# A change to a kernel

A Trainium2 kernel in raw Bass. Each change is traced through the code before it is run; then its result is given, and at the end why.

## The inputs

From the reference program:

~~~python
D_MODEL = 1024
BATCH = 1
SEQ = 512
DEPTH = 1
MEM_LEN = 256
HG_HEADS = 4
HG_DK = 128
HG_DV = 128
HG_WIDTH = HG_HEADS * HG_DV
HG_CHUNK = 64
SG_GROUPS = 4
SG_DIM = 128
SG_WIDTH = SG_GROUPS * SG_DIM
SG_CHUNK = 128
MIX_WIDTH = HG_WIDTH + SG_WIDTH
IN_WIDTH = 4 * HG_WIDTH + 2 * SG_WIDTH
X_HEADS = 4
X_HEAD_DIM = D_MODEL // X_HEADS
D_FF = 2816
ALPHA = (2.0 * DEPTH) ** 0.25
BETA = (8.0 * DEPTH) ** -0.25
LN_EPS = 1e-5
GRID_W = 64
CTX_LEN = 256
D_BRANCH = D_MODEL // 2
NA_HEAD_DIM = 64
NA_HEADS = D_BRANCH // NA_HEAD_DIM
WIN_ROWS = 8
WIN_COLS = 16
Q_COLS = 16
BAND_COLS = min(Q_COLS + WIN_COLS, GRID_W)
SHORT_CONV_W = 3
CONF_CONV_W = 31
N_BRANCH = 3
EPS = 1e-6
NEG_INF = -1e30
A_Q = 0 * D_BRANCH
A_K = 1 * D_BRANCH
A_V = 2 * D_BRANCH
A_Z = 3 * D_BRANCH
B_B = 4 * D_BRANCH
B_C = 5 * D_BRANCH
B_V = 6 * D_BRANCH
B_Z = 7 * D_BRANCH
C_GLU = 8 * D_BRANCH
C_Z = 10 * D_BRANCH
GATES = 11 * D_BRANCH
D_IN = GATES + N_BRANCH * D_MODEL
_drawn_inputs = setup_inputs
def setup_inputs(seed=0):
    out = dict(first_inputs(seed))
    for name, value in second_inputs(seed + 1).items():
        if name != "x":
            out[name + "_2"] = value
    return out
def setup_inputs(seed=0):
    import zlib
    import numpy as np
    out = dict(_drawn_inputs(seed))
    spreads = {}
    factors = {'ln1_b': 3.6,
     'hg_norm_g': 3.753,
     'sg_ln_g': 5.224,
     'sg_ln_b': 8.0,
     'sg_b_s': 3.923,
     'ln2_b': 4.285,
     'mem_ln_g': 8.0,
     'mem_ln_b': 8.0,
     'ln3_b': 4.113,
     'ln4_b': 4.294,
     'ctx_2': 3.162,
     'q_norm_g_2': 8.0,
     'k_norm_g_2': 8.0,
     'rpb_2': 41.192,
     'conv_conf_b_2': 8.0,
     'ln_conf_g_2': 6.695,
     'ln_conf_b_2': 26.2}
    for name, (base, spread) in spreads.items():
        noise = np.random.default_rng([zlib.crc32(name.encode()), seed]).standard_normal(out[name].shape)
        drawn = base * np.exp(spread * noise) if base else spread * noise
        out[name] = __import__('jax').numpy.asarray(drawn.astype(out[name].dtype))
    for name, factor in factors.items():
        out[name] = (out[name] * factor).astype(out[name].dtype)
    return out
~~~

## The kernel

This version passes the check below. Parts that the changes do not touch are left out, as marked.

~~~python
from contextlib import ExitStack
import concourse.bass as bass
import numpy as np
from concourse import mybir
F32 = mybir.dt.float32
F32R = mybir.dt.float32r
I32 = mybir.dt.int32
ACT = mybir.ActivationFunctionType
ALU = mybir.AluOpType
AX = mybir.AxisListType.X
P = 128
T = 512
D = 1024
KD = D // P
TB = T // P
F_FF = 2816
KF = F_FF // P
M = 256
# ... lines 19 to 21 left out
KW = W5 // P
ALPHA = 2.0 ** 0.25
# ... lines 24 to 27 left out
HD = 64
ROWS, GRID = 8, 64
QC, BAND = 16, 32
NCB = GRID // QC
# ... lines 32 to 39 left out
RING = 4
SB = 8
S_FFN1 = 0
S_DOWN1 = S_FFN1 + 2 * KF
DOWN_STRIPS = 3
# ... lines 45 to 49 left out
S_CTXK = S_XQ + KD
S_XO = S_CTXK + KW
S_CTXV = S_XO + KD
S_FFN2 = S_CTXV + KW
S_DOWN2 = S_FFN2 + 2 * KF
# ... lines 55 to 62 left out
G_DOWN1 = G_FFN1 + 2 * KF
G_MIX = G_DOWN1 + KD
G_WOUT = G_MIX + 24
G_MEMK = G_WOUT + KD
ADA_STRIPS = 24
# ... lines 68 to 70 left out
G_PV = G_CTXK + KW
UNITS = 2 * XH
G_XO = G_PV + UNITS
G_CTXV = G_XO + KD
G_FFN2 = G_CTXV + MB
G_DOWN2 = G_FFN2 + 2 * KF
# ... lines 77 to 88 left out
class Nth:
    def __init__(self, base, per=0, i=0):
        assert per % RING == 0
        self.base, self.per, self.i = base, per, i
        self.slot = base % RING
        self.turn = base // RING + (per // RING) * i if per else base // RING
        self.n = base + per * i if per else base
    def plus(self, k):
        return Nth(self.base + k, self.per, self.i)
def ge(eng, sem, value):
    if not (isinstance(value, int) and value <= 0):
        eng.wait_ge(sem, value)
class Chain:
    def __init__(self, eng, sem):
        self.eng, self.sem, self.n, self.extra = eng, sem, 0, 0
# ... lines 104 to 113 left out
def hybrid_blocks(nc, stream, ada_in, cond_in, x_in, mem_in, ctx_in, cols_in, const_in, mask_in, rows_in, wst_in, band_in, rpb_in,
                  out):
    with ExitStack() as ctx:
        def sem(name):
            return ctx.enter_context(nc.semaphore(name))
# ... lines 119 to 121 left out
        aux = ctx.enter_context(nc.psum_tensor("aux", [P, 4, T], F32))
# ... lines 123 to 126 left out
        with ExitStack() as ph:
            cond_row = sb("cond_row", [P, 2, D], F32, ph)
            ada_prod = sb("ada_prod", [P, 2, D], F32, ph)
        a_hi = sb("a_hi", [P, KD, T], F32R)
        a_lo = sb("a_lo", [P, KD, T], F32R)
# ... lines 132 to 136 left out
        mean_d = sb("mean_d", [P, P])
        mean_w = sb("mean_w", [P, P])
# ... lines 139 to 145 left out
        zsum, rstd = work[:, 0], work[:, 1]
        sq = sb("sq", [P, 2, T])
        ctxk = sb("ctxk", [P, KW, M])
        ctxv = sb("ctxv", [P, MB, W5])
        ada_w = [ctxk[:].rearrange("p c t -> p (c t)"), ctxv[:].rearrange("p c t -> p (c t)")]
        def col(name, c=0, n=1):
            at, _ = COLS[name]
            return cols[:, at + c:at + c + n]
        with ExitStack() as ph:
            hid_hi = sb("hid_hi", [P, KF, T], F32R, ph)
            hid_lo = sb("hid_lo", [P, KF, T], F32R, ph)
# ... lines 157 to 174 left out
        with ExitStack() as ph:
            side = sb("side", [P, KD, M], F32, ph)
            side_hi = sb("side_hi", [P, KD, M], F32R, ph)
            side_lo = sb("side_lo", [P, KD, M], F32R, ph)
# ... lines 179 to 218 left out
        strip_done = sem("strip_done")
        proj_read = [sem(f"proj_read{b}") for b in range(RING)]
        in_cols, in_const, in_mask, in_mem, in_ctx, in_band = (
            sem(n) for n in ("in_cols", "in_const", "in_mask", "in_mem", "in_ctx", "in_band"))
        in_x = [sem(f"in_x{n}") for n in range(4)]
        const_set = sem("const_set")
        dve_step, act_step = sem("dve_step"), sem("act_step")
        x_hi, x_lo = sem("x_hi"), sem("x_lo")
        in_cond, cond_silu = sem("in_cond"), sem("cond_silu")
        hid_h, hid_l = sem("hid_h"), sem("hid_l")
# ... lines 229 to 234 stand in the diff
        lb_max, lb_exp = sem("lb_max"), sem("lb_exp")
        m_sig, m_f, m_k, m_lf, m_b, m_fresh, m_zero = (
            sem(n) for n in ("m_sig", "m_f", "m_k", "m_lf", "m_b", "m_fresh", "m_zero"))
        l_diff, l_exp, l_fac, l_mm, l_put = (
            sem(n) for n in ("l_diff", "l_exp", "l_fac", "l_mm", "l_put"))
        i_diff, i_expd, i_expb, i_ke, i_qe, i_tr, i_ket, i_kv, i_state, i_o, i_copy, i_osq, i_ms, i_std, i_on = (
            sem(n) for n in ("i_diff", "i_expd", "i_expb", "i_ke", "i_qe", "i_tr", "i_ket", "i_kv", "i_state", "i_o",
# ... lines 242 to 257 left out
        LN_EXP = "natural_log_exp_and_others"
        def inverse_root(chain, dst, src, eps):
            chain.link(nc.scalar.activation(dst, src, ACT.Ln, bias=eps_c[:, eps:eps + 1]))
            return nc.scalar.activation(dst, dst, ACT.Exp, scale=-0.5)
        def result(eng, st, g):
            eng.wait_ge(strip_done, st.n + 1)
            return proj[:, g.slot]
        def split_hi(act, st):
            if isinstance(st.n, int) and st.n >= STRIPS:
                return
            act.wait_ge(raw_in[st.slot], 16 * st.turn + 16)
            ge(act, strip_done, st.n - (RING - 1))
            nc.scalar.activation(w_hi[:, st.slot], raw[:, st.slot], ACT.Copy).then_inc(hi_ready, 1)
        def split_lo(dve, st):
            if isinstance(st.n, int) and st.n >= STRIPS:
                return
            dve.wait_ge(hi_ready, st.n + 1)
            nc.vector.tensor_tensor(w_lo[:, st.slot], raw[:, st.slot], w_hi[:, st.slot].bitcast(F32),
                                    ALU.subtract).then_inc(lo_ready, 1)
        def product(dst, wh, wl, xh, xl, start, stop, moving_weights=False):
# ... lines 278 to 282 left out
        def feature_strip(pe, st, g, xh, xl, first=0, blocks=SB, last=True, order=None, ready=None, n=T, blk0=0):
            pe.wait_ge(lo_ready, st.n + 1)
            if first == 0:
                ge(pe, proj_read[g.slot], g.turn)
            for j, k in enumerate(order or range(blocks)):
                if ready:
                    ready(k)
                at = (blk0 + k) * P
                mm = product(proj[:, g.slot, :n], w_hi[:, st.slot, at:at + P], w_lo[:, st.slot, at:at + P],
                             xh[:, first + k], xl[:, first + k], first == 0 and j == 0, last and j == blocks - 1)
            mm.then_inc(strip_done, 1)
        def strip_pair(pe, st, g, xh, xl, ready, order=None):
# ... lines 295 to 305 left out
        def token_strip(pe, st, q, groups, xh, xl, ready=None):
            pe.wait_ge(lo_ready, st.n + 1)
            for kk in range(2):
# ... lines 309 to 311 left out
                for t, g in enumerate(groups):
                    if k == 0:
                        ge(pe, proj_read[g.slot], g.turn)
                    mm = product(proj[:, g.slot], w_hi[:, st.slot, kk * W5:(kk + 1) * W5],
                                 w_lo[:, st.slot, kk * W5:(kk + 1) * W5], xh[:, k, t * P:(t + 1) * P],
# ... lines 317 to 352 stand in the diff
                pe.wait_ge(zsum_step, m.z0 + 1 + m.chunks)
                nc.tensor.matmul(aux[:, 0, :m.n], m.mean[:], zsum[:, :m.n], start=True, stop=True).then_inc(n_mean, 1)
                return
            pe.wait_ge(zsum_step, m.z0 + m.chunks)
            nc.tensor.matmul(aux[:, 0], m.mean[:], zsum, start=True, stop=False)
            g = m.groups[-1]
            pe.wait_ge(proj_read[g.slot], g.turn + 1)
            nc.tensor.matmul(aux[:, 0], m.mean[:], h[:, KD - 1], start=False, stop=True).then_inc(n_mean, 1)
        def pe_stats(pe, m):
            if m.summed:
                pe.wait_ge(n_acc, m.a0 + m.chunks - 1)
# ... lines 364 to 372 stand in the diff
                nc.vector.tensor_tensor(m.src[:, c], m.src[:, c], aux[:, 0, :m.n], ALU.subtract).then_inc(n_cent, 1)
        def act_squares(act, m, ready=None, shift=None, lo=0, hi=None):
            if lo == 0:
                nc.scalar.preload_act_table_set(LN_EXP)
            for c in range(lo, hi or m.chunks):
                if m.ck is None:
                    ready(c)
                else:
                    act.wait_ge(n_cent, 8 * m.ck + c + 1)
                if c >= 2 and m.summed:
                    act.wait_ge(n_acc, m.a0 + max(1, c - 2))
                elif c >= 2:
                    act.wait_ge(n_stat, m.t0 + c - 1)
                nc.scalar.activation(sq[:, c % 2, :m.n], m.src[:, c], ACT.Square,
                                     bias=shift(c) if shift else 0.0).then_inc(n_sq, 1)
        def act_std(act, m, chain):
            act.wait_ge(n_stat, m.t0 + (1 if m.summed else m.chunks))
            inverse_root(chain, rstd[:, :m.n], aux[:, 1, :m.n], m.eps).then_inc(n_std, 1)
        def dve_normalise(dve, m, lo=0, hi=None, before=None):
            if lo == 0:
                dve.wait_ge(n_std, m.k + 1)
            for c in range(lo, m.chunks + 1 if hi is None else hi):
# ... lines 395 to 402 stand in the diff
                                                   m.hi[:, c - 1].bitcast(F32), ALU.add,
                                                   ALU.subtract).then_inc(n_lo, 1)
        def act_hi(act, m, lo=0, hi=None):
            for c in range(lo, m.chunks if hi is None else hi):
                act.wait_ge(n_xn, m.c0 + c + 1)
                nc.scalar.activation(m.hi[:, c], m.dst[:, c], ACT.Identity, bias=m.shift(c)).then_inc(n_hi, 1)
        def pool_shift(pool, m):
            for c in range(m.chunks):
# ... lines 411 to 421 stand in the diff
                                        sq[:, c % 2, :m.n], ALU.add).then_inc(n_acc, 1)
        def pool_sum(pool, m, ready):
            ge(pool, n_mean, m.ck)
            nc.gpsimd.memset(zsum[:, :m.n], 0.0).then_inc(zsum_step, 1)
            for c in range(m.chunks):
                ready(c)
                pool.wait_ge(zsum_step, m.z0 + 1 + c)
                nc.gpsimd.tensor_tensor(zsum[:, :m.n], zsum[:, :m.n], m.src[:, c], ALU.add).then_inc(zsum_step, 1)
        def pool_residual_sum(pool, m, beside=None):
            ge(pool, n_mean, m.ck)
            nc.gpsimd.memset(zsum, 0.0).then_inc(zsum_step, 1)
            for c in range(KD - 1):
                g = m.groups[c]
                pool.wait_ge(proj_read[g.slot], g.turn + 1)
                pool.wait_ge(zsum_step, m.z0 + 1 + c)
                nc.gpsimd.tensor_tensor(zsum, zsum, h[:, c], ALU.add).then_inc(zsum_step, 1)
                if c == 1 and beside:
# ... lines 439 to 462 stand in the diff
                    strip_pair(pe, Nth(s0), Nth(g0), a_hi, a_lo, ready)
                for j in range(2 if first and pair else 0, 4):
                    feature_strip(pe, Nth(s0 + j, 4, i), Nth(g0 + j, 4, i), a_hi, a_lo,
                                  ready=ready if first and j == 0 else None)
# ... lines 467 to 481 stand in the diff
                    st, g = Nth(s0 + j, 4, i), Nth(g0 + j, 4, i)
                    split_hi(act, st.plus(3))
                    if j % 2 == 0:
                        res = result(act, st, g)
                        if not first:
                            act.wait_ge(proj_read[g.plus(1).slot], g.plus(1).turn)
                        nc.scalar.activation(sq[:, j // 2], res, ACT.Silu).then_inc(proj_read[g.slot], 1)
                    else:
                        act.wait_ge(proj_read[g.slot], g.turn + 1)
                        hc = hid_hi[:, bass.ds(2 * i + j // 2, 1)].rearrange("p a t -> p (a t)") if not first \
# ... lines 492 to 496 left out
        def dve_ffn(dve, s0, g0, hid0):
            def two(i, first):
                for j in range(4):
                    st, g = Nth(s0 + j, 4, i), Nth(g0 + j, 4, i)
                    split_lo(dve, st.plus(3))
                    if j % 2:
                        gate_g = Nth(g0 + j - 1, 4, i)
                        res = result(dve, st, g)
                        dve.wait_ge(proj_read[gate_g.slot], gate_g.turn + 1)
                        nc.vector.tensor_tensor(work[:, j // 2], sq[:, j // 2], res,
                                                ALU.mult).then_inc(proj_read[g.slot], 1)
                        dve.wait_ge(hid_h, hid0 + j // 2 + 1 + 2 * i)
                        a, b = (x[:, bass.ds(2 * i + j // 2, 1)].rearrange("p a t -> p (a t)") if not first
                                else x[:, j // 2] for x in (hid_lo, hid_hi))
                        nc.vector.tensor_tensor(a, work[:, j // 2], b.bitcast(F32), ALU.subtract).then_inc(hid_l, 1)
# ... lines 512 to 529 stand in the diff
                dve.wait_ge(cond_silu, 1)
            for c in range(2):
# ... lines 532 to 546 stand in the diff
                [P, 3 * KD, 2]), ALU.add).then_inc(ada_out, 1)
        def act_only_splits(act, s0, lo, hi):
            for n in range(lo, hi):
                split_hi(act, Nth(s0 + n + 3))
        def dve_only_splits(dve, s0, lo, hi):
            for n in range(lo, hi):
                split_lo(dve, Nth(s0 + n + 3))
# ... lines 554 to 599 left out
        def dve_put(dve, lev):
# ... lines 601 to 603 left out
            if lev < LEVELS - 1:
# ... lines 605 to 607 left out
                for b in range(2):
                    part = slice(HB * b, HB * (b + 1))
                    dst = score[part, :, :, part].rearrange("p c h (b two n) -> p (c h) b two n", two=2,
# ... lines 611 to 654 left out
        def pe_mix(pe):
            for i in range(24):
                st = Nth(S_MIX + i)
                if 8 <= i < 16:
                    g0 = G_MIX + (i // 4) * 4
# ... lines 660 to 709 left out
        def act_mix(act, chain):
# ... lines 711 to 717 left out
            for i in range(24):
                st, g = Nth(S_MIX + i), Nth(G_MIX + i)
                split_hi(act, st.plus(3))
                if i < 4:
                    res = result(act, st, g)
# ... lines 723 to 727 left out
                if 4 <= i < 8:
                    res = result(act, st, g)
# ... lines 730 to 751 left out
                if 16 <= i < 20:
                    res = result(act, st, g)
# ... lines 754 to 770 left out
                if i >= 20:
                    res = result(act, st, g)
# ... lines 773 to 778 left out
        def dve_mix(dve, chain):
# ... lines 780 to 784 left out
            def gating(gg):
# ... lines 786 to 788 left out
                dst = aux[:, gg].rearrange("p (c t) -> p c t", c=TB)
# ... lines 790 to 793 left out
            for i in range(24):
# ... lines 795 to 833 left out
                if i == 16:
                    for t in range(TB):
                        dve.wait_ge(proj_read[Nth(G_MIX + 12 + t).slot], Nth(G_MIX + 12 + t).turn + 1)
                        for gg in range(HH):
                            last = nc.vector.bn_stats(bnst[:, 4 * t + gg], sv[:, t, gg * P:(gg + 1) * P])
# ... lines 839 to 876 left out
            gating(3)
            mix_lo_of(6)
            mix_lo_of(7)
            split_lo(dve, Nth(S_WOUT + 3))
        def pool_mix(pool):
# ... lines 882 to 888 stand in the diff
            for dst, src in ((levmask[:].rearrange("p l t -> p (l t)"), mask_in[:, 0:LEVELS * 64]),
                             (idmask[:], mask_in[:, LEVELS * 64:]),
                             (wst[:].rearrange("p g t -> p (g t)"), wst_in),
                             (rows[:].rearrange("p a t -> p (a t)"), rows_in.partition_broadcast(P))):
                pool.dma_start(dst, src).then_inc(in_mask, 16)
# ... lines 894 to 937 left out
        def pe_attention(pe):
# ... lines 939 to 952 left out
            def turn(u):
# ... lines 954 to 981 left out
        def dve_attention(dve, chain):
# ... lines 983 to 992 left out
            def take(u):
                dve.wait_ge(a_hi_s, u + 1)
                hd, pr = u // 2, u % 2
                dst = (x[:, 2 * hd:2 * hd + 2, pr * M:(pr + 1) * M] for x in (a_lo, a_hi))
                lo, hi = dst
# ... lines 998 to 1073 left out
        def pe_ctxv(pe, lo, hi):
            for n in range(lo, hi):
                token_strip(pe, Nth(S_CTXV + n), n, [Nth(G_CTXV + t) for t in range(MB)], side_hi, side_lo)
# ... lines 1077 to 1088 left out
        def grid(x, rows, at, n, r0=0):
# ... lines 1090 to 1243 left out
        CONV_TAPS = {2: 5, 3: 5, 4: 4, 5: 2, 6: 3, 7: 4, 8: 4, 9: 4}
# ... lines 1245 to 1249 left out
        def dve_conv(dve, c, step, chain):
# ... lines 1251 to 1257 left out
            for tap in range(t0, t0 + CONV_TAPS[step]):
                src = glu[:, tap:tap + T]
# ... lines 1260 to 1267 left out
        def dve_na(dve, i, first, chain):
# ... lines 1269 to 1281 left out
            for j in range(NA_STRIPS):
# ... lines 1283 to 1314 left out
                if j == 10:
                    res = result(dve, st, g)
# ... lines 1317 to 1333 left out
                if j == 11:
                    dve.wait_ge(u_pv, UN + UN * i)
                    dst = chunk(y[:, 0], i).rearrange("p (r b q) -> p r b q", b=NCB, q=QC)
                    src = aux[:, 3].rearrange("p (b r q) -> p r b q", b=NCB, q=QC)
                    nc.vector.tensor_tensor(dst, src, nza[:].rearrange("p (r b q) -> p r b q", b=NCB, q=QC),
                                            ALU.mult).then_inc(na_ya, 1)
        def pool_na(pool, i, first):
            if not first:
                pool.wait_ge(u_max, UN * i)
            src = rpb_in[:, 2 * i:2 * i + 2] if first else rpb_in[:, bass.ds(2 * i, 2)]
# ... lines 1344 to 1357 left out
        def pe_merge(pe, i, first, fill=None):
# ... lines 1359 to 1379 left out
        def act_merge(act, i, first, fill=None):
# ... lines 1381 to 1395 left out
        def dve_merge(dve, i, first, chain, fill=None):
            link = chain.link
            for q in range(RING):
                n = RING * i + q
                for j in range(MERGE_STRIPS):
# ... lines 1401 to 1406 left out
                    for br in ((0, 1), (2,))[j - 3]:
# ... lines 1408 to 1410 left out
                        res = result(dve, st, gb)
# ... lines 1412 to 1423 left out
        def _(sp):
            def load(s, t, t_int):
                if t_int:
                    sp.wait_ge(lo_ready, RING * t + s - RING + 1)
                src = stream[RING * t + s] if isinstance(t, int) else \
# ... lines 1429 to 1437 left out
                    load(s, t, 1)
        @block.gpsimd
        def _(pool):
            for dst, value in ((ones_full, 1.0), (mean_d, 1.0 / D), (mean_w, 1.0 / W5), (mean_p, 1.0 / P)):
                nc.gpsimd.memset(dst[:], value).then_inc(const_set, 1)
# ... lines 1443 to 1449 stand in the diff
            pool.wait_ge(mix_lo, HH)
            pool.wait_ge(mix_lo_pool, HH)
            pool.dma_start(side[:], mem_in).then_inc(in_mem, 16)
            pool_sum(pool, MEMN, lambda c: pool.wait_ge(in_mem, 16) if c == 0 else None)
            pool_residual_sum(pool, LN2, beside=lambda: pool_squares(pool, MEMN))
            pool_shift(pool, LN2)
# ... lines 1456 to 1465 stand in the diff
            nc.gpsimd.memset(glu[:], 0.0).then_inc(b_edge, 1)
            pool.dma_start(band[:].rearrange("p k t -> p (k t)"), band_in).then_inc(in_band, 16)
            pool.wait_ge(in_band, 16)
            pool.wait_ge(ck_ready, 1)
            for t in range(MB):
                g = Nth(G_CTXV + t)
                pool.wait_ge(proj_read[g.slot], g.turn + 1)
# ... lines 1473 to 1477 left out
        def _(act):
# ... lines 1479 to 1484 left out
            for c in range(KD):
                act.wait_ge(in_x[c // 2], 16)
                nc.scalar.activation(a_hi[:, c], h[:, c], ACT.Copy).then_inc(x_hi, 1)
            split_hi(act, Nth(1))
            split_hi(act, Nth(2))
# ... lines 1490 to 1498 stand in the diff
                act_only_splits(act, S_WOUT, n + 1, n + 2)
                if n == 3:
                    act_squares(act, MEMN)
                if n == 5:
                    act_std(act, MEMN, chain)
# ... lines 1504 to 1513 left out
            for n in range(KD):
# ... lines 1515 to 1518 left out
                if n == 1:
                    act_squares(act, CTXN, ready=lambda c: act.wait_ge(in_ctx, 16), hi=4)
                if n == 2:
                    act_squares(act, CTXN, ready=lambda c: act.wait_ge(in_ctx, 16), lo=4)
                if n == 4:
                    act_std(act, CTXN, chain)
                if 4 <= n < 8:
# ... lines 1526 to 1542 stand in the diff
            act_na(act, 0, True, chain)
            with act.Fori(1, KW) as i:
                chain.enter(2, i - 1)
                act_na(act, i, False, chain)
                chain.leave(KW - 1)
            def split_y(b):
# ... lines 1549 to 1575 left out
        def _(dve):
# ... lines 1577 to 1585 left out
            for c in range(KD):
                dve.wait_ge(x_hi, c + 1)
                nc.vector.tensor_tensor(a_lo[:, c], h[:, c], a_hi[:, c].bitcast(F32), ALU.subtract).then_inc(x_lo, 1)
            split_lo(dve, Nth(1))
            split_lo(dve, Nth(2))
            dve.wait_ge(lb_exp, 1)
            link(nc.vector.tensor_tensor(lbv[:, 3], lbv[:, 1], lbv[:, 2], ALU.add))
            link(nc.vector.reciprocal(lbv[:, 6], lbv[:, 3]))
# ... lines 1594 to 1601 stand in the diff
            dve.wait_ge(n_raw, LN1.r0 + KD)
            for n in range(KD):
                st, g = wout_at(n)
                nc.vector.scalar_tensor_tensor(h[:, n], result(dve, st, g), 1.0 / ALPHA, h[:, n], ALU.mult,
                                               ALU.add).then_inc(proj_read[g.slot], 1)
                split_lo(dve, st.plus(4))
# ... lines 1608 to 1618 left out
            for which in range(2):
                nc.vector.scalar_tensor_tensor(mod_a[:, which], modv[:, KD:2 * KD, which], 1.0, col("norm_g", 0, KD),
                                               ALU.add, ALU.mult).then_inc(mod_ready, 1)
            dve_only_splits(dve, S_MEMK, 14, 16)
            for n in range(KD):
                split_lo(dve, Nth(S_XQ + n + 3))
                if n == 4:
                    dve.wait_ge(mod_ready, 2)
                if 4 <= n < 8:
# ... lines 1628 to 1641 stand in the diff
            with dve.Fori(1, KW) as i:
                chain.enter(NA_LINKS, i - 1)
                dve_na(dve, i, False, chain)
                chain.leave(KW - 1)
            def split_y(b):
                for k in range(KW):
# ... lines 1648 to 1662 left out
            for n in range(KD):
                st, g = Nth(S_WO + n), Nth(G_WO + n)
                split_lo(dve, st.plus(3))
                nc.vector.scalar_tensor_tensor(h[:, n], result(dve, st, g), modv[:, 2 * KD + n, 0:1], h[:, n],
                                               ALU.mult, ALU.add).then_inc(proj_read[g.slot], 1)
        @block.tensor
# ... lines 1669 to 1677 stand in the diff
            strip_pair(pe, *wout_at(0), mix_h, mix_l, mix_ready, order=MIX_ORDER)
            for n in range(2, KD):
                if n == 6:
                    pe_stats(pe, MEMN)
                feature_strip(pe, *wout_at(n), mix_h, mix_l)
                if n == 3:
# ... lines 1684 to 1689 left out
            for n in range(KD):
                feature_strip(pe, Nth(S_XQ + n), Nth(G_XQ + n), a_hi, a_lo,
                              ready=lo_ready_of(pe, LN2) if n == 0 else None)
                if n == 3:
                    pe_stats(pe, CTXN)
            pe_attention(pe)
            pe_ctxk_norm(pe)
# ... lines 1697 to 1713 stand in the diff
                pe_na(pe, i, False)
            pe_mean(pe, CONFN)
            pe_merge(pe, 0, True, [lambda: pe_stats(pe, CONFN), lambda: None, lambda: None])
            with pe.Fori(1, KD // RING) as i:
                pe_merge(pe, i, False)
            for n in range(KD):
# ... lines 1720 to 1726 left out
def down_strips(w):
    blocks = feature_major(w)
# ... lines 1729 to 1826 left out
~~~

## The check

Each version is built for the chip and then run in the instruction-level simulator with its race detector on. The run must end, and the outputs must be finite and agree with the reference within bounds. A version can fail by a data race, a semaphore race, a deadlock, NaN or inf, wrong values, a read of memory that it has not written, or a refusal by the build. The simulator fills memory that was never written with NaN and refuses most reads of bytes that still belong to an earlier tile.

## Change 1, to the kernel above

~~~diff
--- before.py
+++ after.py
@@ -229,6 +229,8 @@
         zsum_step, n_mean, n_cent, n_sq, n_acc, n_stat, n_std, n_xn, n_hi, n_raw, n_lo = (
             sem(n) for n in ("zsum_step", "n_mean", "n_cent", "n_sq", "n_acc", "n_stat", "n_std", "n_xn",
                              "n_hi", "n_raw", "n_lo"))
+        r_sum, r_mid, r_shift, r_sq, r_acc, r_mean, r_ms, r_var, r_cent = (
+            sem(n) for n in ("r_sum", "r_mid", "r_shift", "r_sq", "r_acc", "r_mean", "r_ms", "r_var", "r_cent"))
         ada_load = [sem(f"ada_load{n}") for n in range(2)]
         ada_step, ada_out = sem("ada_step"), sem("ada_out")
         mod_ready = sem("mod_ready")
@@ -317,36 +319,39 @@
                                  xl[:, k, t * P:(t + 1) * P], k == 0, k == KD - 1, moving_weights=True)
             mm.then_inc(strip_done, 1)
         class Norm:
-            def __init__(self, k, ck, n, chunks, src, dst, gain, shift, hi, lo, eps, mean, groups=None):
+            def __init__(self, k, ck, n, chunks, src, dst, gain, shift, hi, lo, eps, mean, groups=None,
+                         r=None):
                 self.k, self.ck, self.n, self.chunks, self.src, self.dst = k, ck, n, chunks, src, dst
                 self.gain, self.shift, self.hi, self.lo, self.eps, self.mean = gain, shift, hi, lo, eps, mean
                 self.c0 = 8 * k
+                self.r = r
+                self.q0 = {1: 0, 2: 8, 3: 16, 6: 24, 7: 32}.get(k)
                 self.summed = k in (1, 3)
                 self.a0 = {1: 0, 3: 7}.get(k)
-                self.t0 = (0, 8, 9, 17, 18, 26, 34, 42)[k]
+                self.t0 = {1: 0, 2: 1, 3: 9, 6: 10, 7: 18}.get(k)
                 self.h0 = {0: 0, 1: 8, 2: 16, 3: 24, 4: 32, 6: 40}.get(k)
                 self.r0 = {0: 0, 2: 8, 4: 16, 5: 24}.get(k)
-                self.z0 = (0, 8, 17, 25, 33, 41)[ck or 0]
+                self.z0 = (0, 9, 17)[ck or 0]
                 self.groups = groups
         def wout_at(n):
             return Nth(S_WOUT + n), Nth(G_WOUT + n)
         def groups_of(g0):
             return [Nth(g0 + c) for c in range(KD)]
-        LN1 = Norm(0, 0, T, KD, h, h, lambda c: col("ln1_g", c), lambda c: col("ln1_b", c), a_hi, a_lo, 0, mean_d,
-                   groups_of(G_DOWN1))
-        MEMN = Norm(1, 1, M, KD, side, side, lambda c: col("mem_g", c), lambda c: col("mem_b", c), side_hi, side_lo,
+        LN1 = Norm(0, None, T, KD, h, h, lambda c: col("ln1_g", c), lambda c: col("ln1_b", c), a_hi, a_lo, 0, mean_d,
+                   groups_of(G_DOWN1), 0)
+        MEMN = Norm(1, 0, M, KD, side, side, lambda c: col("mem_g", c), lambda c: col("mem_b", c), side_hi, side_lo,
                     1, mean_d)
-        LN2 = Norm(2, 2, T, KD, h, h, lambda c: col("ln2_g", c), lambda c: col("ln2_b", c), a_hi, a_lo, 0, mean_d,
+        LN2 = Norm(2, 1, T, KD, h, h, lambda c: col("ln2_g", c), lambda c: col("ln2_b", c), a_hi, a_lo, 0, mean_d,
                    [wout_at(c)[1] for c in range(KD)])
         CTXN = Norm(3, None, M, KD, side, side, lambda c: mod_a[:, 1, c:c + 1], lambda c: modv[:, c, 1:2],
                     side_hi, side_lo, 2, mean_d)
-        LN3 = Norm(4, 3, T, KD, h, h, lambda c: col("ln3_g", c), lambda c: col("ln3_b", c), a_hi, a_lo, 0, mean_d,
-                   groups_of(G_XO))
-        LN4 = Norm(5, 4, T, KD, h, h, lambda c: col("ln4_g", c), lambda c: col("ln4_b", c), None, None, 0, mean_d,
-                   groups_of(G_DOWN2))
+        LN3 = Norm(4, None, T, KD, h, h, lambda c: col("ln3_g", c), lambda c: col("ln3_b", c), a_hi, a_lo, 0, mean_d,
+                   groups_of(G_XO), 1)
+        LN4 = Norm(5, None, T, KD, h, h, lambda c: col("ln4_g", c), lambda c: col("ln4_b", c), None, None, 0, mean_d,
+                   groups_of(G_DOWN2), 2)
         MODN = Norm(6, None, T, KD, h, hm, lambda c: mod_a[:, 0, c:c + 1], lambda c: modv[:, c, 0:1], a_hi, a_lo, 2,
                     mean_d)
-        CONFN = Norm(7, 5, T, KW, y[:, 2], y[:, 2], lambda c: col("lnc_g", c), lambda c: col("lnc_b", c), None, None,
+        CONFN = Norm(7, 2, T, KW, y[:, 2], y[:, 2], lambda c: col("lnc_g", c), lambda c: col("lnc_b", c), None, None,
                      2, mean_w)
         def pe_mean(pe, m):
             if not m.groups:
@@ -364,9 +369,88 @@
                 nc.tensor.matmul(aux[:, 1, :m.n], m.mean[:], rstd[:, :m.n], start=True, stop=True).then_inc(n_stat, 1)
                 return
             for c in range(m.chunks):
-                pe.wait_ge(n_sq, m.c0 + c + 1)
+                pe.wait_ge(n_sq, m.q0 + c + 1)
                 nc.tensor.matmul(aux[:, 1, :m.n], m.mean[:], sq[:, c % 2, :m.n], start=(c == 0),
                                  stop=(c == m.chunks - 1)).then_inc(n_stat, 1)
+        def residual_done(eng, m, c):
+            eng.wait_ge(proj_read[m.groups[c].slot], m.groups[c].turn + 1)
+        def pool_running(pool, m):
+            for c in (1, 2, 3):
+                residual_done(pool, m, c)
+                if c == 1:
+                    residual_done(pool, m, 0)
+                else:
+                    pool.wait_ge(r_sum, 5 * m.r + c - 1)
+                nc.gpsimd.tensor_tensor(zsum, h[:, 0] if c == 1 else zsum, h[:, c], ALU.add).then_inc(r_sum, 1)
+            pool.wait_ge(r_mid, m.r + 1)
+            for c in (5, 6):
+                residual_done(pool, m, c)
+                if c == 5:
+                    pool.wait_ge(r_shift, 8 * m.r + 5)
+                else:
+                    pool.wait_ge(r_sum, 5 * m.r + 4)
+                nc.gpsimd.tensor_tensor(zsum, h[:, 4] if c == 5 else zsum, h[:, c], ALU.add).then_inc(r_sum, 1)
+        def pe_mid(pe, m):
+            pe.wait_ge(r_sum, 5 * m.r + 3)
+            ge(pe, r_shift, 8 * m.r)
+            nc.tensor.matmul(aux[:, 2], mean_w[:], zsum, start=True, stop=True).then_inc(r_mid, 1)
+        def pe_moments(pe, m, beside=None):
+            pe.wait_ge(r_sum, 5 * m.r + 5)
+            ge(pe, r_cent, 8 * m.r)
+            nc.tensor.matmul(aux[:, 0], mean_d[:], zsum, start=True, stop=False)
+            pe.wait_ge(r_acc, 6 * m.r + 6)
+            nc.tensor.matmul(aux[:, 1], mean_d[:], rstd, start=True, stop=False)
+            if beside:
+                beside()
+            residual_done(pe, m, KD - 1)
+            nc.tensor.matmul(aux[:, 0], mean_d[:], h[:, KD - 1], start=False, stop=True).then_inc(r_mean, 1)
+            pe.wait_ge(r_sq, 9 * m.r + KD)
+            nc.tensor.matmul(aux[:, 1], mean_d[:], sq[:, 1], start=False, stop=True).then_inc(r_ms, 1)
+        def dve_shift(dve, m):
+            dve.wait_ge(r_mid, m.r + 1)
+            for c in range(KD):
+                if c == 4:
+                    residual_done(dve, m, 4)
+                nc.vector.tensor_tensor(h[:, c], h[:, c], aux[:, 2], ALU.subtract).then_inc(r_shift, 1)
+        def act_square(act, m, c):
+            if c == 0:
+                nc.scalar.preload_act_table_set(LN_EXP)
+            if c <= 4:
+                act.wait_ge(r_shift, 8 * m.r + c + 1)
+            else:
+                residual_done(act, m, c)
+            if c >= 2:
+                act.wait_ge(r_acc, 6 * m.r + max(1, c - 2))
+            nc.scalar.activation(sq[:, c % 2], h[:, c], ACT.Square).then_inc(r_sq, 1)
+        def dve_add_square(dve, m, c):
+            dve.wait_ge(r_sq, 9 * m.r + c + 1)
+            if c > 1:
+                dve.wait_ge(r_acc, 6 * m.r + c - 1)
+            nc.vector.tensor_tensor(rstd, sq[:, 0] if c == 1 else rstd, sq[:, c % 2], ALU.add).then_inc(r_acc, 1)
+        def dve_residual_of(dve, m, c, st, factor):
+            g = m.groups[c]
+            res = result(dve, st, g)
+            if c >= 5:
+                dve.wait_ge(r_shift, 8 * m.r + c + 1)
+            nc.vector.scalar_tensor_tensor(h[:, c], res, factor, h[:, c], ALU.mult,
+                                           ALU.add).then_inc(proj_read[g.slot], 1)
+        def dve_recentre(dve, m, c):
+            if c == KD - 1:
+                dve.wait_ge(r_sq, 9 * m.r + KD)
+            nc.vector.tensor_tensor(h[:, c], h[:, c], aux[:, 0], ALU.subtract).then_inc(r_cent, 1)
+        def act_mean_square(act, m):
+            act.wait_ge(r_mean, m.r + 1)
+            act.wait_ge(r_acc, 6 * m.r + 6)
+            nc.scalar.activation(sq[:, 0], aux[:, 0], ACT.Square).then_inc(r_sq, 1)
+        def act_running_std(act, m, chain):
+            act.wait_ge(r_var, m.r + 1)
+            inverse_root(chain, rstd, rstd, m.eps).then_inc(n_std, 1)
+        def dve_variance(dve, m):
+            dve.wait_ge(r_sq, 9 * m.r + KD + 1)
+            dve.wait_ge(r_ms, m.r + 1)
+            nc.vector.tensor_tensor(rstd, aux[:, 1], sq[:, 0], ALU.subtract).then_inc(r_var, 1)
+            dve_recentre(dve, m, 0)
+            dve_recentre(dve, m, 1)
         def dve_centre(dve, m):
             dve.wait_ge(n_mean, m.ck + 1)
             for c in range(m.chunks):
@@ -395,8 +479,12 @@
                 if c < m.chunks:
                     if before is not None:
                         dve.wait_ge(n_raw, before.r0 + c + 1)
+                    if m.r is not None:
+                        dve.wait_ge(r_cent, 8 * m.r + c + 1)
                     nc.vector.scalar_tensor_tensor(m.dst[:, c], m.src[:, c], m.gain(c), rstd[:, :m.n], ALU.mult,
                                                    ALU.mult).then_inc(n_xn, 1)
+                    if m.r is not None and c + 2 < KD:
+                        dve_recentre(dve, m, c + 2)
                 if c >= 1 and m.lo is not None:
                     dve.wait_ge(n_hi, m.h0 + c)
                     nc.vector.scalar_tensor_tensor(m.lo[:, c - 1], m.dst[:, c - 1], m.shift(c - 1),
@@ -411,11 +499,11 @@
                 if m.hi is not None:
                     pool.wait_ge(n_lo, m.h0 + c + 1)
                 else:
-                    pool.wait_ge(n_sq, MODN.c0 + c + 1)
+                    pool.wait_ge(n_sq, MODN.q0 + c + 1)
                 nc.gpsimd.tensor_scalar(m.dst[:, c], m.dst[:, c], 1.0, m.shift(c), ALU.mult, ALU.add).then_inc(n_raw, 1)
         def pool_squares(pool, m):
             for c in range(1, m.chunks):
-                pool.wait_ge(n_sq, m.c0 + c + 1)
+                pool.wait_ge(n_sq, m.q0 + c + 1)
                 if c > 1:
                     pool.wait_ge(n_acc, m.a0 + c - 1)
                 nc.gpsimd.tensor_tensor(rstd[:, :m.n], sq[:, 0, :m.n] if c == 1 else rstd[:, :m.n],
@@ -439,24 +527,6 @@
                     beside()
         def lo_ready_of(pe, m):
             return lambda k: pe.wait_ge(n_lo, m.h0 + k + 1)
-        def dve_residual(dve, s0, g0, factor, per_out=1, before=None):
-            if before is not None:
-                dve.wait_ge(n_raw, before.r0 + KD)
-            with dve.Fori(0, KD // RING) as i:
-                for q in range(RING):
-                    for j in range(per_out):
-                        st = Nth(s0 + q * per_out + j, RING * per_out, i)
-                        split_lo(dve, st.plus(3))
-                    g = Nth(g0 + q, RING, i)
-                    res = result(dve, st, g)
-                    hc = h[:, bass.ds(RING * i + q, 1)].rearrange("p a t -> p (a t)")
-                    nc.vector.scalar_tensor_tensor(hc, res, factor, hc, ALU.mult,
-                                                   ALU.add).then_inc(proj_read[g.slot], 1)
-        def act_splits(act, s0, n):
-            assert n % RING == 0
-            with act.Fori(0, n // RING) as i:
-                for q in range(RING):
-                    split_hi(act, Nth(s0 + 3 + q, RING, i))
         def pe_ffn(pe, s0, g0, ready, pair=False):
             def two(i, first):
                 if first and pair:
@@ -467,15 +537,15 @@
             two(0, True)
             with pe.Fori(1, KF // 2) as i:
                 two(i, False)
-        def pe_down(pe, s0, g0, hid0):
-            with pe.Fori(0, KD // RING) as i:
-                for q in range(RING):
-                    for j in range(DOWN_STRIPS):
-                        if q == 0:
-                            pe.wait_ge(hid_l, hid0 + min(KF, SB * (j + 1)))
-                        feature_strip(pe, Nth(s0 + q * DOWN_STRIPS + j, RING * DOWN_STRIPS, i), Nth(g0 + q, RING, i),
-                                      hid_hi, hid_lo, first=SB * j, blocks=min(SB, KF - SB * j),
-                                      last=(j == DOWN_STRIPS - 1))
+        def pe_down(pe, s0, g0, hid0, m):
+            for c in range(KD):
+                for j in range(DOWN_STRIPS):
+                    if c == 0:
+                        pe.wait_ge(hid_l, hid0 + min(KF, SB * (j + 1)))
+                    feature_strip(pe, Nth(s0 + c * DOWN_STRIPS + j), Nth(g0 + c), hid_hi, hid_lo, first=SB * j,
+                                  blocks=min(SB, KF - SB * j), last=(j == DOWN_STRIPS - 1))
+                if c == 4:
+                    pe_mid(pe, m)
         def act_ffn(act, s0, g0):
             def two(i, first):
                 for j in range(4):
@@ -512,18 +582,36 @@
             two(0, True)
             with dve.Fori(1, KF // 2) as i:
                 two(i, False)
-        def act_down_ada(act):
-            act.dma_start(ada_w[0], ada_in[0]).then_inc(ada_load[0], 16)
-            act.wait_ge(strip_done, S_DOWN1)
-            act.dma_start(cond_row[:].rearrange("p c k -> p (c k)"), cond_in.partition_broadcast(P)).then_inc(in_cond, 16)
-            for a in range(ADA_STRIPS):
-                split_hi(act, Nth(S_DOWN1 + a + 3))
-                if a == 0:
-                    act.wait_ge(in_cond, 16)
-                    nc.scalar.activation(cond_row[:], cond_row[:], ACT.Silu).then_inc(cond_silu, 1)
-                if a + 1 < ADA_STRIPS:
-                    ge(act, ada_step, 2 * a)
-                    act.dma_start(ada_w[(a + 1) % 2], ada_in[a + 1]).then_inc(ada_load[(a + 1) % 2], 16)
+        DOWN_SQUARES = {16: (0, 1), 17: (2, 3), 18: (4,), 19: (5,), 22: (6,)}
+        DOWN_ADDS = {17: (1,), 18: (2, 3), 19: (4,), 20: (5,), 23: (6,)}
+        XO_SQUARES = {5: (0, 1, 2, 3), 6: (4, 5), 7: (6,)}
+        XO_ADDS = {5: (1, 2), 6: (3, 4), 7: (5, 6)}
+        def act_down(act, s0, m, beside=None):
+            for a in range(DOWN_STRIPS * KD):
+                split_hi(act, Nth(s0 + a + 3))
+                if beside:
+                    beside(a)
+                for c in DOWN_SQUARES.get(a, ()):
+                    act_square(act, m, c)
+        def dve_down(dve, s0, m, beside=None):
+            for a in range(DOWN_STRIPS * KD):
+                split_lo(dve, Nth(s0 + a + 3))
+                if beside:
+                    beside(a)
+                for c in DOWN_ADDS.get(a, ()):
+                    dve_add_square(dve, m, c)
+                c, j = a // DOWN_STRIPS, a % DOWN_STRIPS
+                if j == DOWN_STRIPS - 1:
+                    dve_residual_of(dve, m, c, Nth(s0 + a), 0.5 / ALPHA)
+                    if c == 4:
+                        dve_shift(dve, m)
+        def act_ada(act, a):
+            if a == 0:
+                act.wait_ge(in_cond, 16)
+                nc.scalar.activation(cond_row[:], cond_row[:], ACT.Silu).then_inc(cond_silu, 1)
+            if a + 1 < ADA_STRIPS:
+                ge(act, ada_step, 2 * a)
+                act.dma_start(ada_w[(a + 1) % 2], ada_in[a + 1]).then_inc(ada_load[(a + 1) % 2], 16)
         def dve_ada(dve, a):
             dve.wait_ge(ada_load[a % 2], 16 * (a // 2 + 1))
             if a == 0:
@@ -532,15 +620,6 @@
                 ge(dve, ada_step, 2 * a + c - 1)
                 nc.vector.scalar_tensor_tensor(ada_prod[:, c], ada_w[a % 2], 1.0, cond_row[:, c], ALU.mult, ALU.mult,
                                                accum_out=modv[:, a, c:c + 1]).then_inc(ada_step, 1)
-        def dve_down_ada(dve):
-            for a in range(ADA_STRIPS):
-                st, g = Nth(S_DOWN1 + a), Nth(G_DOWN1 + a // DOWN_STRIPS)
-                split_lo(dve, st.plus(3))
-                dve_ada(dve, a)
-                if a % DOWN_STRIPS == DOWN_STRIPS - 1:
-                    hc = h[:, a // DOWN_STRIPS]
-                    nc.vector.scalar_tensor_tensor(hc, result(dve, st, g), 0.5 / ALPHA, hc, ALU.mult,
-                                                   ALU.add).then_inc(proj_read[g.slot], 1)
         def dve_ada_bias(dve):
             dve.wait_ge(ada_step, 2 * ADA_STRIPS)
             nc.vector.tensor_tensor(modv[:], modv[:], col("b_ada", 0, 3 * KD).unsqueeze(2).to_broadcast(
@@ -882,7 +961,7 @@
             pool.wait_ge(hid_l, KF)
             pool.wait_ge(strip_done, S_MIX)
             nc.gpsimd.memset(score[:].rearrange("p c h t -> p (c h t)"), 0.0).then_inc(m_zero, 1)
-            pool.wait_ge(n_mean, 1)
+            pool.wait_ge(r_mean, 1)
             nc.gpsimd.memset(work[:, 0], 1.0).then_inc(m_fresh, 1)
             pool.wait_ge(m_fresh, 1)
             nc.gpsimd.memset(work[:, 0, 0:T:P], 0.0).then_inc(m_fresh, 1)
@@ -1443,7 +1522,7 @@
             for n, value in enumerate((LN_EPS / ALPHA ** 2, LN_EPS, EPS, 0.0)):
                 nc.gpsimd.memset(eps_c[:, n:n + 1], value).then_inc(const_set, 1)
             pool.wait_ge(hid_l, KF)
-            pool_residual_sum(pool, LN1)
+            pool_running(pool, LN1)
             pool.wait_ge(in_cols, 16)
             pool_shift(pool, LN1)
             pool_mix(pool)
@@ -1456,10 +1535,11 @@
             pool.wait_ge(n_lo, MEMN.h0 + KD)
             pool.dma_start(side[:], ctx_in).then_inc(in_ctx, 16)
             pool_squares(pool, CTXN)
-            pool_residual_sum(pool, LN3)
+            pool.wait_ge(n_mean, 2)
+            pool_running(pool, LN3)
             pool_shift(pool, LN3)
             pool.wait_ge(hid_l, 2 * KF)
-            pool_residual_sum(pool, LN4)
+            pool_running(pool, LN4)
             pool_shift(pool, LN4)
             pool.wait_ge(n_lo, MODN.h0 + KD)
             nc.gpsimd.memset(cv[:], 0.0).then_inc(b_edge, 1)
@@ -1490,9 +1570,13 @@
             act.wait_ge(lb_max, 2)
             nc.scalar.activation(lbv[:, 1:3], lbv[:, 1:3], ACT.Exp).then_inc(lb_exp, 1)
             act_ffn(act, S_FFN1, G_FFN1)
-            act_down_ada(act)
-            act_squares(act, LN1)
-            act_std(act, LN1, chain)
+            act.dma_start(ada_w[0], ada_in[0]).then_inc(ada_load[0], 16)
+            act.wait_ge(strip_done, S_DOWN1)
+            act.dma_start(cond_row[:].rearrange("p c k -> p (c k)"), cond_in.partition_broadcast(P)).then_inc(in_cond, 16)
+            act_down(act, S_DOWN1, LN1, lambda a: act_ada(act, a))
+            act_square(act, LN1, KD - 1)
+            act_mean_square(act, LN1)
+            act_running_std(act, LN1, chain)
             act_hi(act, LN1)
             act_mix(act, chain)
             for n in range(KD):
@@ -1526,17 +1610,23 @@
                     act_hi(act, CTXN, *MEM_HI_PARTS[n - 4])
             act_attention(act)
             act_ctxk_norm(act, chain)
-            act_only_splits(act, S_XO, 0, KD)
-            act_squares(act, LN3)
-            act_only_splits(act, S_CTXV, 0, 2)
-            act_std(act, LN3, chain)
+            for n in range(KD):
+                split_hi(act, Nth(S_XO + n + 3))
+                for c in XO_SQUARES.get(n, ()):
+                    act_square(act, LN3, c)
+            act_only_splits(act, S_CTXV, 0, 1)
+            act_square(act, LN3, KD - 1)
+            act_mean_square(act, LN3)
+            act_only_splits(act, S_CTXV, 1, 2)
+            act_running_std(act, LN3, chain)
             act_only_splits(act, S_CTXV, 2, 4)
             act_ctxv_take(act)
             act_hi(act, LN3)
             act_ffn(act, S_FFN2, G_FFN2)
-            act_splits(act, S_DOWN2, DOWN_STRIPS * KD)
-            act_squares(act, LN4)
-            act_std(act, LN4, chain)
+            act_down(act, S_DOWN2, LN4)
+            act_square(act, LN4, KD - 1)
+            act_mean_square(act, LN4)
+            act_running_std(act, LN4, chain)
             act_squares(act, MODN, ready=lambda c: act.wait_ge(n_xn, LN4.c0 + c + 1), shift=LN4.shift)
             act_std(act, MODN, chain)
             act_hi(act, MODN)
@@ -1594,8 +1684,8 @@
             link(nc.vector.tensor_tensor(lbv[:, 4], lbv[:, 1], lbv[:, 6], ALU.mult))
             link(nc.vector.tensor_scalar(lbv[:, 5], lbv[:, 4], -1.0, 1.0, ALU.mult, ALU.add))
             dve_ffn(dve, S_FFN1, G_FFN1, 0)
-            dve_down_ada(dve)
-            dve_centre(dve, LN1)
+            dve_down(dve, S_DOWN1, LN1, lambda a: dve_ada(dve, a))
+            dve_variance(dve, LN1)
             dve_normalise(dve, LN1)
             dve_ada_bias(dve)
             dve_mix(dve, chain)
@@ -1628,14 +1718,22 @@
                     dve_normalise(dve, CTXN, *MEM_PARTS[n - 4])
             dve_attention(dve, chain)
             dve_ctxk_norm(dve)
-            dve_residual(dve, S_XO, G_XO, 1.0 / ALPHA, before=LN2)
-            dve_centre(dve, LN3)
-            dve_only_splits(dve, S_CTXV, 0, 2)
-            dve_only_splits(dve, S_CTXV, 2, 4)
+            dve.wait_ge(n_raw, LN2.r0 + KD)
+            for n in range(KD):
+                split_lo(dve, Nth(S_XO + n + 3))
+                for c in XO_ADDS.get(n, ()):
+                    dve_add_square(dve, LN3, c)
+                dve_residual_of(dve, LN3, n, Nth(S_XO + n), 1.0 / ALPHA)
+                if n == 4:
+                    dve_shift(dve, LN3)
+            dve_only_splits(dve, S_CTXV, 0, 1)
+            dve_variance(dve, LN3)
+            dve_only_splits(dve, S_CTXV, 1, 4)
             dve_normalise(dve, LN3)
             dve_ffn(dve, S_FFN2, G_FFN2, KF)
-            dve_residual(dve, S_DOWN2, G_DOWN2, 0.5 / ALPHA, DOWN_STRIPS, before=LN3)
-            dve_centre(dve, LN4)
+            dve.wait_ge(n_raw, LN3.r0 + KD)
+            dve_down(dve, S_DOWN2, LN4)
+            dve_variance(dve, LN4)
             dve_normalise(dve, LN4)
             dve_normalise(dve, MODN, before=LN4)
             dve_na(dve, 0, True, chain)
@@ -1669,9 +1767,8 @@
         def _(pe):
             pe.wait_ge(const_set, 8)
             pe_ffn(pe, S_FFN1, G_FFN1, lambda k: pe.wait_ge(x_lo, k + 1))
-            pe_down(pe, S_DOWN1, G_DOWN1, 0)
-            pe_mean(pe, LN1)
-            pe_stats(pe, LN1)
+            pe_down(pe, S_DOWN1, G_DOWN1, 0, LN1)
+            pe_moments(pe, LN1)
             pe.wait_ge(in_const, 16)
             pe_mix(pe)
             mix_ready = lambda k: pe.wait_ge(mix_lo, k - HH + 1) if k >= HH else pe.wait_ge(mix_lo_pool, k + 1)
@@ -1697,17 +1794,15 @@
             for u in range(UNITS - RING, UNITS):
                 g = Nth(G_PV + u)
                 pe.wait_ge(proj_read[g.slot], g.turn + 1)
-            with pe.Fori(0, KD // RING) as i:
-                for q in range(RING):
-                    feature_strip(pe, Nth(S_XO + q, RING, i), Nth(G_XO + q, RING, i), a_hi, a_lo)
-            pe_mean(pe, LN3)
-            pe_ctxv(pe, 0, 2)
-            pe_stats(pe, LN3)
-            pe_ctxv(pe, 2, 4)
+            for n in range(KD):
+                feature_strip(pe, Nth(S_XO + n), Nth(G_XO + n), a_hi, a_lo)
+                if n == 4:
+                    pe_mid(pe, LN3)
+            pe_moments(pe, LN3, beside=lambda: pe_ctxv(pe, 0, 1))
+            pe_ctxv(pe, 1, 4)
             pe_ffn(pe, S_FFN2, G_FFN2, lo_ready_of(pe, LN3), pair=True)
-            pe_down(pe, S_DOWN2, G_DOWN2, KF)
-            pe_mean(pe, LN4)
-            pe_stats(pe, LN4)
+            pe_down(pe, S_DOWN2, G_DOWN2, KF, LN4)
+            pe_moments(pe, LN4)
             pe_stats(pe, MODN)
             pe_na(pe, 0, True)
             with pe.Fori(1, KW) as i:
~~~

### Trace

1. Hunks in order.
- Nine semaphores: r_sum, r_mid, r_shift, r_sq, r_acc, r_mean, r_ms, r_var, r_cent.
- `Norm` gains `r` and `q0`; `t0`, `z0` and `ck` are renumbered.
- `pe_stats` uses `q0`. New helpers touch zsum (`work[:, 0]`), rstd (`work[:, 1]`), `sq`, `h` and aux banks 0, 1, 2.
- `dve_normalise` interleaves recentring; `pool_shift` and `pool_squares` use `q0`.
- The residual and down loops are unrolled, with `pe_mid` after c == 4. Square and add tables are attached to strips, and the ada work moves into `beside`.
- `pool_mix` waits on r_mean. Pool, ACT, DVE and PE call sites for LN1, LN3 and LN4 are rewired.

2. Do the old counters still add up? n_stat comes from MEMN 1, LN2 8, CTXN 1, MODN 8, so the bases are 0, 1, 9, 10, 18, as written. n_sq comes from 8 each for MEMN, LN2, CTXN, MODN: 0, 8, 16, 24, 32. zsum_step: MEMN memset + 8 = 9, LN2 memset + 7 = 8, so z0 = 0, 9, 17. `pe_mean` waits 0+1+8 = 9 and 9+8 = 17. n_cent has 8 for `ck` 0 and 8 for 1. `m.ck is None` still separates ck 0 from None. n_std and n_xn keep k, because every norm still increments them.

3. `ge(pool, n_mean, m.ck)` is now no wait at all for MEMN. Can its memset of zsum overtake LN1's PE read? `pool_mix` runs before it with `pool.wait_ge(r_mean, 1)`. The zsum matmul precedes the h[:, 7] matmul that increments r_mean, and the Trainium skill's page "TensorE: Matmul & The Clock Gate" says matmuls complete in program order. CONFN waits only n_mean 2, but LN4's zsum reader precedes r_mean 3, then r_sq, n_std and n_xn. MODN's squares follow those, and `pool_shift(LN4)` waits for them. LN3 has an explicit `pool.wait_ge(n_mean, 2)`.

4. Arithmetic. Chunks 0..3 cover 512 features, and `mean_w` holds 1/512, so aux 2 is their mean. Subtracting it makes their sum zero, so starting zsum again from h[:, 4] + h[:, 5] + h[:, 6] and adding h[:, 7] gives the whole sum. Chunks 5..7 are shifted before their residual, chunk 4 after it; both are linear and give the same value. rstd holds squares 0..6, sq[:, 1] holds square 7. The variance is the mean square minus the squared mean in the shifted frame, and `dve_recentre` subtracts aux 0. The shift limits cancellation.

5. Pool, r = 0: c=1 waits residuals 1 and 0, r_sum 1; c=2 waits 1; c=3 waits 2, reaching 3. `pe_mid` needs 3. c=5 waits r_mid 1, so the PE has finished with zsum, and r_shift 5, so h[:, 4] is shifted; r_sum 4. c=6 waits 4, giving 5. `pe_moments` needs 5. r = 1 starts at 5 and ends at 10.

6. Does the DVE read its own fresh writes? `dve_shift` waits r_mid, which follows residuals 0..3; chunk 4 has `residual_done`; chunks 5..7 are stable from the n_raw waits (LN3, LN4) or the input. Residual c >= 5 waits r_shift c+1. Recentring chunk 7 waits r_sq 8, behind residual 7; chunk 6 was seen through add 6's r_sq 7 wait. Normalise waits r_cent c+1, which recentre(c) gave.

7. The sq ring. Square 2 overwrites sq[:, 0] after r_acc 1, and add 1 read it. Square 3 overwrites sq[:, 1], also read by add 1, with r_acc 1. Square 4 waits 2 (add 2 read slot 0), square 5 waits 3, square 6 waits 4, square 7 waits 5. The mean square overwrites slot 0 after r_acc 6. Totals are 9 r_sq and 6 r_acc, matching `9 * m.r` and `6 * m.r`.

8. Can the down schedule deadlock?
- a=14: the DVE has split strip 17, does residual 4, and waits r_mid. The PE finishes strip 14 and needs r_sum 3, from residual 3 at a=11. No cycle.
- a=16: ACT splits 19, waits ada_step 32 (DVE a=15, which needs hi 18 from ACT a=15), then squares 0, 1.
- a=17: ACT splits 20 and issues load 18 before its squares; square 2 waits for DVE add 1, which stands at a=17 behind split 20 and ada 17, whose load ACT issued at a=16.
- a=18: DVE adds 2 and 3 use squares from a=17; ACT square 4 waits r_acc 2.
- a=19, 20: square 5, adds 4 and 5; residual 5 was at a=17.
- a=22: square 6 uses residual 6 of a=20. a=23: add 6, residual 7. Square 7 follows.
LN4 has the same order without ada.

9. XO, r = 1. The PE stops at pe_mid after strip 4 for residual 3. ACT n=5 needs five strips done; squares 0, 1, then 2 and 3 wait r_acc 7, which DVE n=5 supplies after split 8. Act n=6: square 4 waits r_acc 8, square 5 waits residual 5 and r_acc 9 (DVE n=6, add 3). DVE add 4 needs square 4, which comes first on ACT. n=7: square 6 needs residual 6 and r_acc 10; adds 5 and 6, residual 7 follow.

10. `pe_moments` with `beside` for LN3: CTXV strip 0 needs its lo split, made at n=5, and groups G_CTXV 0, 1, free after residuals 4 and 5. Strip CTXV+3's split waits only for the eight XO strips. ACT's split CTXV+4 waits for CTXV strip 0, which precedes r_mean. The DVE splits +4..+6 after the variance; ACT supplies +4 before and +5, +6 after the std, which r_var already permits. The total set of splits is unchanged.

11. PSUM. aux 0 is read by ACT (`act_mean_square`) and then by the DVE only after r_sq 9, so the readers do not meet. Is the PE back in aux 0 while recentring goes on? After LN1 the first mix strip needs n_lo for all blocks, hence all recentres. After LN3 come only proj banks, and LN4 waits r_cent 16. After LN4, `pe_stats(MODN)` writes aux 1, behind MODN squares and so behind r_var. The two open groups in `pe_moments` occupy separate banks, which the Trainium skill's page "PSUM — Partial Sum Buffer" permits, since `first_mm` clears only its own bank. aux 2 is rewritten after r_shift 8r. Attention's use of aux 2 is left out; PE's write there follows XO residual 3, behind DVE attention and ctxk norm.

12. rstd: variance overwrites it after r_ms, behind PE's read; ACT's root waits r_var. sq[:, 1] is next overwritten by ACT after r_var. cond_row and ada_prod share bytes with a_hi, but the LN1 writers come after ada 23. GpSimd touches SBUF only. The total of semaphores cannot be formed from the printed lines.

13. No fault follows from the printed lines. The riskiest new access is the early overwrite of `zsum` and shifting of `h` while other engines read them; `pool.wait_ge(r_mid, m.r + 1)` and `dve.wait_ge(r_mid, m.r + 1)` close it. Residual doubt lies in left-out users of n_mean, aux 2 and the semaphore total. The forecast is a pass.

Verdict before the run: it passes the check (chance of passing: 84 in 100).

### Result

The version passed the check.

## Why change 1 passed

A near version failed with a data race:

~~~text
PsumBankConflict: PSUM bank conflict (core 0): Activation READ(aux) and the earlier DVE READ(aux) both use PSUM bank 4, partitions 0-31, and nothing orders them: the earlier instruction is DVE instruction #203 and engine Activation is only synchronized with DVE instructions through #201.
Prior Instruction I-2590 : DVE TensorTensor out=[dt.float32@h_set+512:[[4096, 128], [1, 512]]] in=[dt.float32@h_set+512:[[4096, 128], [1, 512]], dt.float32@aux_set:[[2048, 128], [1, 512]]] op=AluOpType.subtract  update:S[r_cent]++1
[cut]
~~~

From that version to this one:

~~~diff
--- before.py
+++ after.py
@@ -447,12 +447,9 @@
             inverse_root(chain, rstd, rstd, m.eps).then_inc(n_std, 1)
         def dve_variance(dve, m):
-            dve.wait_ge(r_mean, m.r + 1)
-            dve_recentre(dve, m, 0)
-            dve_recentre(dve, m, 1)
             dve.wait_ge(r_sq, 9 * m.r + KD + 1)
             dve.wait_ge(r_ms, m.r + 1)
             nc.vector.tensor_tensor(rstd, aux[:, 1], sq[:, 0], ALU.subtract).then_inc(r_var, 1)
-            dve_recentre(dve, m, 2)
-            dve_recentre(dve, m, 3)
+            dve_recentre(dve, m, 0)
+            dve_recentre(dve, m, 1)
         def dve_centre(dve, m):
             dve.wait_ge(n_mean, m.ck + 1)
@@ -484,9 +481,9 @@
                         dve.wait_ge(n_raw, before.r0 + c + 1)
                     if m.r is not None:
-                        if 1 <= c <= 4:
-                            dve_recentre(dve, m, c + 3)
                         dve.wait_ge(r_cent, 8 * m.r + c + 1)
                     nc.vector.scalar_tensor_tensor(m.dst[:, c], m.src[:, c], m.gain(c), rstd[:, :m.n], ALU.mult,
                                                    ALU.mult).then_inc(n_xn, 1)
+                    if m.r is not None and c + 2 < KD:
+                        dve_recentre(dve, m, c + 2)
                 if c >= 1 and m.lo is not None:
                     dve.wait_ge(n_hi, m.h0 + c)
~~~

The weak place is PSUM bank `aux[:, 0]` once `r_mean` has arrived. ACT reads it in `nc.scalar.activation(sq[:, 0], aux[:, 0], ACT.Square)`, and DVE reads it in every `dve_recentre`.

In this version `dve_variance` starts with `dve.wait_ge(r_sq, 9 * m.r + KD + 1)`. That count (9, 18, 27 for r = 0, 1, 2) is reached only when the mean square, the ninth `r_sq` increment of the norm, has completed. All eight recentres come later in DVE order, so the two readers never meet.

The near version waited only for `r_mean` and ran `dve_recentre` 0 and 1 before that wait. Its message names the earlier DVE subtract, I-2590, on `h_set+512` (chunk 1) with `r_cent`, against an Activation READ of `aux` in bank 4. The Activation instruction is cut from the message; it is likely `act_mean_square`.

The deciding rule comes from the message and from the PSUM page: two engines on one bank and quadrant must be ordered, reads against reads included. The page reports a collision error and mostly wrong data for colliding reads on trn2. The near version on a chip: not run.

The trace in hindsight. The forecast was right. Step 11 decided it: "aux 0 is read by ACT (`act_mean_square`) and then by the DVE only after r_sq 9", which is the order the near version lacked. Step 13 instead ranked the `r_mid` waits on `zsum` and `h` as riskiest.



Recounted: r_sum 5, r_acc 6, r_sq 9 and r_cent 8 per norm; n_stat bases 0, 1, 9, 10, 18; z0 0, 9, 17.

Steps 11, 12 and 13 left attention's use of `aux[:, 2]`, the semaphore total and other n_mean users open on left-out lines. The pass settles these for the check. The near version's fault is absent here.

To carry over. When a norm's mean is left in a PSUM bank and read by both ACT and DVE, check that a semaphore orders the two reads; both waiting for the matmul's increment does not order them with each other.
